# A change to a kernel

A Trainium2 kernel in raw Bass. Each change is traced through the code before it is run; then its result is given, and at the end why.

## The inputs

From the reference program:

~~~python
D_MODEL = 1024
BATCH = 1
SEQ = 256
DEPTH = 2
CHUNK = 64
N_A_LAYERS = DEPTH // 2
N_B_LAYERS = DEPTH - N_A_LAYERS
N_DENSE_LAYERS = (DEPTH + 1) // 2
N_MOE_LAYERS = DEPTH // 2
A_QK_DIM = 64
A_V_DIM = 2 * A_QK_DIM
A_HEADS = D_MODEL // (2 * A_QK_DIM)
A_QK_WIDTH = A_HEADS * 2 * A_QK_DIM
A_V_WIDTH = A_HEADS * A_V_DIM
B_HEAD_DIM = 64
B_Q_HEADS = D_MODEL // B_HEAD_DIM
B_KV_HEADS = 4
B_GROUP = B_Q_HEADS // B_KV_HEADS
WINDOW = 128
WINDOW_CHUNKS = WINDOW // CHUNK
BAND = WINDOW_CHUNKS * CHUNK
N_BUCKETS = 32
MAX_DISTANCE = 128
N_BIAS_HEADS = B_Q_HEADS
D_FF = 2816
N_EXPERTS = 8
TOP_K = 2
D_EXPERT = 3584
Q_BLOCK = 128
MOE_BLOCK = 256
ADA_SCALE = 0.5
EPS = 1e-6
NEG_INF = -1e30
kernel_name = "yoco_diffattn_swa_sink_moe_encoder"
_drawn_inputs = setup_inputs
def setup_inputs(seed: int = 0) -> dict:
    key = jax.random.key(seed)
    ks = iter(jax.random.split(key, 40))
    D = D_MODEL
    def w(shape, fan_in, scale=1.0):
        return jax.random.normal(next(ks), shape, jnp.float32) * (scale * fan_in ** -0.5)
    def gain(shape):
        return 1.0 + 0.05 * jax.random.normal(next(ks), shape, jnp.float32)
    def small(shape, s):
        return s * jax.random.normal(next(ks), shape, jnp.float32)
    return {
        "x": jax.random.normal(next(ks), (BATCH, SEQ, D), jnp.float32),
        "c": jax.random.normal(next(ks), (BATCH, D), jnp.float32),
        "ada_w": w((DEPTH, D, 6 * D), D, ADA_SCALE),
        "ada_b": small((DEPTH, 6 * D), 0.02),
        "norm_attn": gain((DEPTH, D)),
        "norm_ffn": gain((DEPTH, D)),
        "rel_bias": small((N_BUCKETS, N_BIAS_HEADS), 0.5),
        "a_w_qkv": w((N_A_LAYERS, D, 2 * A_QK_WIDTH + A_V_WIDTH), D),
        "a_q_norm": gain((N_A_LAYERS, A_QK_DIM)),
        "a_k_norm": gain((N_A_LAYERS, A_QK_DIM)),
        "a_lambda": small((N_A_LAYERS, 4, A_QK_DIM), 0.1),
        "a_subln": gain((N_A_LAYERS, A_V_DIM)),
        "a_w_o": w((N_A_LAYERS, A_V_WIDTH, D), A_V_WIDTH),
        "kv_ada_w": w((D, 2 * D), D, ADA_SCALE),
        "kv_ada_b": small((2 * D,), 0.02),
        "kv_norm": gain((D,)),
        "kv_w": w((D, 2 * B_KV_HEADS * B_HEAD_DIM), D),
        "kv_k_norm": gain((B_HEAD_DIM,)),
        "b_w_q": w((N_B_LAYERS, D, B_Q_HEADS * B_HEAD_DIM), D),
        "b_q_norm": gain((N_B_LAYERS, B_HEAD_DIM)),
        "b_sinks": small((N_B_LAYERS, B_Q_HEADS), 0.5),
        "b_w_o": w((N_B_LAYERS, B_Q_HEADS * B_HEAD_DIM, D), B_Q_HEADS * B_HEAD_DIM),
        "ffn_w_in": w((N_DENSE_LAYERS, D, 2 * D_FF), D),
        "ffn_w_out": w((N_DENSE_LAYERS, D_FF, D), D_FF),
        "moe_router_w": w((N_MOE_LAYERS, D, N_EXPERTS), D),
        "moe_router_b": small((N_MOE_LAYERS, N_EXPERTS), 0.01),
        "moe_w_in": w((N_MOE_LAYERS, N_EXPERTS, D, 2 * D_EXPERT), D),
        "moe_w_out": w((N_MOE_LAYERS, N_EXPERTS, D_EXPERT, D), D_EXPERT),
    }
def setup_inputs(seed=0):
    import zlib
    import numpy as np
    out = dict(_drawn_inputs(seed))
    spreads = {}
    factors = {'norm_attn': 3.619,
     'a_q_norm': 5.012,
     'a_k_norm': 6.124,
     'a_subln': 2.823,
     'kv_ada_b': 4.77,
     'kv_norm': 3.817,
     'kv_k_norm': 7.118,
     'b_q_norm': 8.0,
     'b_sinks': 8.0,
     'moe_router_b': 13.69}
    for name, (base, spread) in spreads.items():
        noise = np.random.default_rng([zlib.crc32(name.encode()), seed]).standard_normal(out[name].shape)
        drawn = base * np.exp(spread * noise) if base else spread * noise
        out[name] = __import__('jax').numpy.asarray(drawn.astype(out[name].dtype))
    for name, factor in factors.items():
        out[name] = (out[name] * factor).astype(out[name].dtype)
    return out
~~~

## The kernel

This version passes the check below. Parts that the changes do not touch are left out, as marked.

~~~python
import math
from contextlib import ExitStack
from itertools import islice
import concourse.bass as bass
import numpy as np
from concourse import mybir
ALU = mybir.AluOpType
ACT = mybir.ActivationFunctionType
AX = mybir.AxisListType.X
F32 = mybir.dt.float32
F32R = mybir.dt.float32r
I32 = mybir.dt.int32
P = 128
D = 1024
KT = D // P
TB = 2
# ... lines 17 to 20 left out
HEADS = 8
NBIAS = 16
D_FF = 2816
FC = 256
FF_STEPS = D_FF // FC
N_EXP = 8
D_EXP = 3584
EC = 512
E_STEPS = D_EXP // EC
# ... lines 30 to 36 left out
U_FF = U_WO + KT
FF_IN = KT // 2
FF_OUT = FC // P
U_KV = U_FF + FF_STEPS * (FF_IN + FF_OUT)
U_BQ = U_KV + KT // 2
U_BO = U_BQ + KT
U_MOE = U_BO + KT
E_IN = KT
E_OUT = EC // P
E_UNITS = E_IN + E_OUT
MOE_STEPS = N_EXP * E_STEPS
U_END = U_MOE + MOE_STEPS * E_UNITS
MOD0 = (0, 1, 2, 3, 4, 6)
MOD1 = (0, 1, 2, 3, 4, 5)
MODKV = (7, 8)
# ... lines 52 to 64 stand in the diff
SCALE_AT = (17, 19, 21, 23)
# ... lines 66 to 81 left out
DVE_EARLY = len(DVE_PIECES)
DVE_QKV = DVE_PIECES.index((3, 0))
DVE_FF = DVE_EARLY + LATE_PRODUCTS
MOD_READY_EARLY = 6
# ... lines 86 to 92 stand in the diff
    return 16 * (place // RAW_SLOTS + 1)
class Units:
    def __init__(self, first, turn=0, per_turn=0):
        assert per_turn % RAW_SLOTS == 0
        self.first, self.turn, self.per = first, turn, per_turn
    def raw(self, k):
        return ring(self.first + k) % RAW_SLOTS
    def split(self, k):
        return (self.first + k) % SPLIT_SLOTS
    def count(self, k):
        return self.turn * self.per + (self.first + k) if self.per else self.first + k
    def landed(self, k):
        n = 16 * (ring(self.first + k) // RAW_SLOTS + 1)
        return self.turn * (16 * self.per // RAW_SLOTS) + n if self.per else n
class Chain:
    def __init__(self, engine, sem):
        self.engine, self.sem, self.n, self.base = engine, sem, 0, None
# ... lines 110 to 113 left out
def trunk(nc, t):
    ctx = ExitStack()
    with ctx:
        def sb(name, shape, dtype=F32):
            return ctx.enter_context(nc.sbuf_tensor(name, shape, dtype))
        def sem(name):
            return ctx.enter_context(nc.semaphore(name))
# ... lines 121 to 123 left out
        MOD = sb("MOD", [P, 9, D])
        SHR = sb("SHR", [P, 4 * D + NBIAS])
        X = sb("X", [P, TB, D])
        H = sb("H", [P, TB, D])
        HT_HI = sb("HT_HI", [P, KT, TB * P], F32R)
        HT_LO = sb("HT_LO", [P, KT, TB * P], F32R)
# ... lines 130 to 132 left out
        W4 = sb("W4", [P, D])
        S = sb("S", [P, 2, 2, 256])
        CST = sb("CST", [P, CST_COLS])
# ... lines 136 to 144 left out
        ss = sb("ss", [P, TB, 16])
# ... lines 146 to 148 left out
        rt = sb("rt", [P, 8, TB * N_EXP])
        flag = sb("flag", [1, 1], I32)
        tokid = sb("tokid", [P, TB])
# ... lines 152 to 154 left out
        pick = sb("pick", [P, 4, TB * N_EXP])
        PS = ctx.enter_context(nc.psum_tensor("PS", [P, 8, 512], F32))
# ... lines 157 to 159 left out
        ident = CST[:, CST_IDENT:CST_IDENT + P]
        tri = CST[:, CST_TRI:CST_TRI + P]
        iota = CST[:, CST_IOTA:CST_IOTA + P]
# ... lines 163 to 197 left out
        XT_HI = HT_HI[:, 0:4, :].rearrange("p a (b s) -> p (a b) s", b=2)
        XT_LO = HT_LO[:, 0:4, :].rearrange("p a (b s) -> p (a b) s", b=2)
        def f32(ap):
            return ap.bitcast(F32)
# ... lines 202 to 205 left out
        w_used = sem("w_used")
# ... lines 207 to 210 left out
        mod_ready = sem("mod_ready")
# ... lines 212 to 217 left out
        cst_landed = sem("cst_landed")
# ... lines 219 to 247 left out
        attn = {}
# ... lines 249 to 251 left out
        x_new = sem("x_new")
# ... lines 253 to 283 left out
        sc_psum = sem("sc_psum")
# ... lines 285 to 290 stand in the diff
        e_at_psum, e_at_hi, e_at = sem("e_at_psum"), sem("e_at_hi"), sem("e_at")
        ey_ready = sem("ey_ready")
# ... lines 293 to 302 left out
        def overflow_flag(engine):
            engine.wait_ge(flag_ready, 1)
            return engine.value_load(flag[0:1, 0:1], min_val=0, max_val=1)
# ... lines 306 to 445 left out
        def _(pool):
# ... lines 447 to 506 left out
            def moe(p):
                pool.wait_ge(slots_ready, p + 1)
                gathered(XG, H_ROWS, slot_tok[:, 1:2], xg_landed)
                for e in range(N_EXP - 1):
                    if e + 2 < N_EXP:
                        pool.wait_ge(g_psum, N_EXP * p + e + 2)
                        gathered(XG, H_ROWS, slot_tok[:, e + 2:e + 3], xg_landed)
                    pool.wait_ge(ey_ready, N_EXP * p + e + 2)
                    if p and e == 0:
                        for i in range(TB):
                            pool.wait_ge(picked[i], 32)
                    pool.dma_start(Y_ROWS.ap()[e * P:(e + 1) * P, :], Y).then_inc(y_stored, 16)
                    pool.wait_ge(y_stored, 16 * ((N_EXP - 1) * p + e + 1))
                pool.wait_ge(rows_ready, p + 1)
                if p:
                    pool.wait_ge(x_picked, 2 * TB)
                for i in range(TB):
                    for k in range(2):
                        gathered(PICKED[i][k], Y_ROWS, tok_row[:, 2 * i + k:2 * i + k + 1], picked[i])
# ... lines 526 to 534 stand in the diff
        @block.scalar
        def _(act):
# ... lines 537 to 539 left out
            def hi(u, *units):
                for k in units:
                    act.wait_ge(w_landed[u.raw(k)], u.landed(k))
                    if u.first + k >= SPLIT_SLOTS:
                        act.wait_ge(w_used, u.count(k - SPLIT_SLOTS) + 1)
                    nc.scalar.activation(WHI[:, u.split(k), :], WRAW[:, u.raw(k), :], ACT.Copy
                                         ).then_inc(w_hi, 1)
# ... lines 547 to 555 left out
            def load_table(func):
                n = tables[0]
                tables[0] += 1
                nc.scalar.activation(rt[:, 7, n:n + 1], ones[:, 0:1], func)
            roots = [0]
            def root(ap):
                roots[0] += 1
                act.wait_ge(var_ready, roots[0])
                nc.scalar.activation(ap, ap, ACT.Sqrt).then_inc(root_ready, 1)
# ... lines 565 to 568 left out
            def mod_rows(slot, bank, halves_before):
                act.wait_ge(mod_sum, halves_before + 2)
                nc.scalar.activation(MOD[:, slot, :], pair(bank), ACT.Copy).then_inc(mod_ready, 2)
# ... lines 572 to 589 left out
            def attention(a, early=None, between=None):
# ... lines 591 to 613 left out
                                         scale=sm[:, n % S_BUFS, 8:9]).then_inc(sems["o_ready"], 1)
# ... lines 615 to 617 left out
                if a == "A":
                    act.wait_ge(w_used, U_WO)
                    for i in range(TB):
                        nc.scalar.activation(V[:, i, :], pair(4 + 2 * i), ACT.Copy).then_inc(v_copied, 1)
                for n in range(n_all):
# ... lines 623 to 625 left out
                    if n and a == "A":
# ... lines 627 to 640 stand in the diff
            act.dma_start(relb[:, :], t["rel_bias"]).then_inc(toep_in, 16)
            act.dma_start(onehot, t["onehot"]).then_inc(toep_in, 16)
            act.dma_start(X[:, :, :], x_v).then_inc(x_landed, 16)
            act.dma_start(CST[:, :], t["cst"]).then_inc(cst_landed, 16)
# ... lines 645 to 676 left out
            act.wait_ge(w_used, U_QKV + 2 * KT)
# ... lines 678 to 681 left out
            hi(u, 24, 25)
            transposed(4, lambda n: K[:, n // 2, (n % 2) * 512:(n % 2) * 512 + 512], 1, range(0, 4), qkt_psum)
            hi(u, 26, 27)
            load_table(ACT.Exp)
# ... lines 686 to 692 stand in the diff
            ht_his(1, scale=gcol[:, 2:3])
            hi(u, *range(28, 32))
            norm_root(0, 1)
            mod_rows(MOD0[3], 2, 4)
# ... lines 697 to 700 left out
            def f_silu(u, k):
                act.wait_ge(w_used, u.count(k) + 1)
# ... lines 703 to 723 left out
            f_silu(Units(U_FF), FF_IN - 1)
# ... lines 725 to 738 stand in the diff
            act.wait_ge(w_used, U_BQ)
            for i in range(TB):
                nc.scalar.activation(KV[:, i, :], PS[:, 4 + i, :], ACT.Copy).then_inc(kv_copied, 1)
# ... lines 742 to 755 left out
            act.wait_ge(w_used, U_BO)
# ... lines 757 to 761 left out
            nc.scalar.activation(wr_hi[:, :], wr[:, :], ACT.Copy).then_inc(wr_hi_ready, 1)
            norm_root(0, 5)
            hi(u, *range(16, 19))
# ... lines 765 to 783 stand in the diff
                    act.wait_ge(w_used, u.count(k) + 1)
                    nc.scalar.activation(ESIL, PS[:, 0, :], ACT.Silu).then_inc(e_silu, 1)
# ... lines 786 to 807 stand in the diff
                act.wait_ge(selt_psum, p + 1)
                nc.scalar.activation(SELT, PS[:, 7, 0:TB * P], ACT.Copy).then_inc(selt_ready, 1)
                with act.Fori(2, E_STEPS - 1) as j:
# ... lines 811 to 818 stand in the diff
        @block.vector
        def _(dve):
# ... lines 821 to 824 left out
            def lo(u, *units):
                for k in units:
                    dve.wait_ge(w_hi, u.count(k) + 1)
                    V_.tensor_tensor(WLO[:, u.split(k), :], WRAW[:, u.raw(k), :],
                                     f32(WHI[:, u.split(k), :]), ALU.subtract).then_inc(w_lo, 1)
# ... lines 830 to 936 left out
                                     bc(sm[:, n % S_BUFS, 8:10], 64), ALU.mult).then_inc(sems["o_ready"], 1)
# ... lines 938 to 962 left out
            V_.tensor_reduce(neglam[:, 0:2], lv[:, :, 0, :], axis=AX, op=ALU.add).then_inc(sq_read, 1)
# ... lines 964 to 966 left out
            V_.tensor_scalar(nx[:, :, 1:2], nx[:, :, 0:1], 1.0 / D, EPS, ALU.mult, ALU.add).then_inc(var_ready, 1)
# ... lines 968 to 970 left out
# ... lines 971 to 976 stand in the diff
# ... lines 977 to 980 left out
            dve.wait_ge(ada_pe, len(EARLY_PE))
# ... lines 982 to 992 left out
            def lo_and_products(k, n):
                lo(u, k)
                for piece in islice(rest, n):
                    early_product(piece)
# ... lines 997 to 1005 left out
            chain(V_.tensor_scalar(gcol[:, 2:3], gcol[:, 2:3], 1.0 - LAM_INIT, None, ALU.mult))
            def heads_of(ap, h):
                return ap.rearrange("p (h d) -> p h d", h=h)
# ... lines 1009 to 1019 stand in the diff
            dve.wait_ge(bias_landed, 16 * TOEP_HEADS)
            dve.wait_ge(bias_masked, 1)
            biased("A", 0)
# ... lines 1023 to 1063 left out
            def f_pair(it):
                u = Units(first + it * RAW_SLOTS)
                for b in range(2):
# ... lines 1067 to 1070 left out
                    lo(u, 6 * b + 4, 6 * b + 5)
                    late_products(FF_PRODUCTS[it * 2 + b] - 4)
# ... lines 1073 to 1083 stand in the diff
            residual(1, MOD0[5])
            for i in range(TB):
# ... lines 1086 to 1091 stand in the diff
                norm(i, MOD1[1], MOD[:, MOD1[0], :], 4)
            u = Units(U_BQ)
            lo(u, 0, 1)
# ... lines 1095 to 1120 left out
            V_.tensor_tensor(wr_lo[:, :], wr[:, :], f32(wr_hi[:, :]), ALU.subtract).then_inc(wr_ready, 1)
            dve.wait_ge(mod_ready, MOD_READY_EARLY + 2 * (LATE_SCALE_F + 1))
            fold(MOD1[4], MOD[:, MOD1[4], :], 5)
            dve.wait_ge(block_out, 4)
# ... lines 1125 to 1146 stand in the diff
            shape4 = [P, TB, N_EXP, N_EXP]
            above = W4[:, 0:128].rearrange("p (i e f) -> p i e f", i=TB, e=N_EXP)
            equal = W4[:, 128:256].rearrange("p (i e f) -> p i e f", i=TB, e=N_EXP)
# ... lines 1150 to 1168 left out
            V_.tensor_scalar(flag[:, :], small[0:1, 6:7], float(P), None, ALU.is_gt).then_inc(flag_ready, 1)
            def moe(p):
                steps0 = MOE_STEPS * p
                if p:
                    V_.tensor_scalar(rt[:, 5, :], rt[:, 5, :], -float(P), None, ALU.add).then_inc(pos_next, 1)
                    dve.wait_ge(pos_next, 1)
                for e in range(N_EXP):
# ... lines 1176 to 1185 stand in the diff
                    chain(V_.scalar_tensor_tensor(valid3, expert, float(N_EXP - 1), valid3, ALU.is_lt, ALU.mult))
# ... lines 1187 to 1193 stand in the diff
                        chain(V_.tensor_reduce(small[:, 8 + 2 * k:10 + 2 * k], part3, axis=AX, op=ALU.add))
# ... lines 1195 to 1200 stand in the diff
                                                  small[:, 8 + 2 * k + i:9 + 2 * k + i])
# ... lines 1202 to 1205 left out
                def selw():
                    e = N_EXP - 1
                    for i in range(TB):
                        V_.tensor_scalar(SELW[:, i, :], iota, pos[:, i, e:e + 1], wt[:, i, e:e + 1],
                                         ALU.is_equal, ALU.mult).then_inc(selw_ready, 1)
                def add_picked(n):
# ... lines 1212 to 1217 left out
                    V_.scalar_tensor_tensor(X[:, i, :], PICKED[i][k], tok_w[:, 2 * i + k:2 * i + k + 1], X[:, i, :],
                                            ALU.mult, ALU.add).then_inc(x_picked, 1)
                def slots():
                    dve.wait_ge(slots_psum, p + 1)
                    V_.tensor_copy(slot_tok[:, :], PS[:, 7, 0:N_EXP]).then_inc(slots_ready, 1)
                def y(e, last):
                    dve.wait_ge(w_used, last)
# ... lines 1225 to 1230 stand in the diff
                                     f32(XT_HI.rearrange("p k s -> p (k s)")), ALU.subtract).then_inc(xt_ready, 1)
                def act(s):
                    dve.wait_ge(e_silu, s + (steps0 + 1))
                    V_.tensor_tensor(EACT, ESIL, PS[:, 1, :], ALU.mult).then_inc(e_act, 1)
# ... lines 1235 to 1247 stand in the diff
                def steps(e, before=None):
                    turn = e * E_STEPS
                    step(Units(base, turn, E_UNITS) if not isinstance(e, int) else Units(base + turn * E_UNITS),
                         turn + 1, before)
                    with dve.Fori(1, E_STEPS - 1) as j:
                        step(Units(base, turn + j, E_UNITS), j + (turn + 1))
                def turn_over(e):
                    xt(e + 1)
                    last = e * E_STEPS + (E_STEPS - 1)
# ... lines 1257 to 1270 stand in the diff
                    turn_over(e)
                e = N_EXP - 1
                turn = e * E_STEPS
# ... lines 1274 to 1285 left out
                for half in range(2):
                    cols = slice(half * 512, half * 512 + 512)
                    V_.tensor_tensor(Y[:, cols], PS[:, 3 + half, :], MOD[:, MOD1[5], cols], ALU.mult
                                     ).then_inc((ey_half, ey_ready)[half], 1)
                for half in range(2):
                    cols = slice(half * 512, half * 512 + 512)
                    for i in range(TB):
# ... lines 1293 to 1301 stand in the diff
        @block.tensor
        def _(pe):
# ... lines 1304 to 1311 left out
            def block_products(u, k, i, bank):
                s, rows = u.split(k), slice(i * P, i * P + P)
# ... lines 1314 to 1344 left out
            def ht_transposes(src, parts):
                for i, half, ready, count in parts:
                    pe.wait_ge(ready, count)
                    for k in range(4 * half, 4 * half + 4):
                        at = (k % 2) * 256 + i * P
# ... lines 1350 to 1361 left out
            def keep_clock(bank, count):
                for _ in range(count):
                    mm(PS[:, bank, :], HT_HI[:, 0, 0:P], HT_HI[:, 0:2, :].rearrange("p k s -> p (k s)"))
# ... lines 1365 to 1385 left out
            def logits(a, *ns):
                sems = attn[a]
                for n in ns:
# ... lines 1389 to 1391 left out
                    for m in range(2):
                        rows = slice(m * 64, m * 64 + 64)
# ... lines 1394 to 1399 left out
            def attention(a, ahead):
                sems = attn[a]
                def transposes(n):
# ... lines 1403 to 1409 left out
                    for m in range(1 if a == "A" else 2):
                        for kt in range(i + 1):
                            at = m * 256 + kt * P
# ... lines 1413 to 1419 left out
                        pe.wait_ge(sems["o_ready"], n)
# ... lines 1421 to 1435 left out
                for n in range(n_all):
# ... lines 1437 to 1443 left out
                    if n:
# ... lines 1445 to 1450 stand in the diff
                products(n_all - 1)
# ... lines 1452 to 1456 left out
            pe.wait_ge(cst_landed, 16)
# ... lines 1458 to 1465 left out
            def early_piece(c, k):
# ... lines 1467 to 1469 left out
                for half in range(2):
                    done = mm(PS[:, 4 + half, :], condT[:, k:k + 1].broadcast_to([P, P]),
# ... lines 1472 to 1479 left out
            def mod_sums(used, slot, bank):
                pe.wait_ge(ada_used, used)
                for half in range(2):
                    mm(PS[:, bank + half, :], ones, MOD[:, slot, half * 512:half * 512 + 512]
                       ).then_inc(mod_sum, 1)
# ... lines 1485 to 1537 left out
            def f_out(u, k0, c, start, stop):
                split_ready(u, k0)
                s = u.split(k0)
                for i in range(TB):
                    rows = slice(c * 256 + i * P, c * 256 + i * P + P)
# ... lines 1543 to 1577 left out
            for i in range(TB):
                for c in range(2):
                    split_ready(u, c)
                    s, rows = u.split(c), slice(c * 256 + i * P, c * 256 + i * P + P)
# ... lines 1582 to 1585 left out
                    if i:
                        last.then_inc(w_used, 1)
                if i == 0:
# ... lines 1589 to 1599 stand in the diff
                split_ready(u, k)
                pe.wait_ge(ht_lo, 12 + k + 1)
                s = u.split(k)
                for kt in range(2):
                    cols, kk = slice(kt * 512, kt * 512 + 512), 2 * k + kt
                    for i in range(TB):
                        rows = slice(i * P, i * P + P)
                        last = split_mm(PS[:, 4 + i, :], HT_HI[:, kk, rows], HT_LO[:, kk, rows], WHI[:, s, cols],
# ... lines 1608 to 1613 stand in the diff
                pe.wait_ge(kdup_ready, 4)
                for b in range(2):
                    for j in (2 * b, 2 * b + 1):
                        for i in range(TB):
                            at = (j % 2) * 256 + i * P
# ... lines 1619 to 1628 left out
                logits("B", 0, 1)
# ... lines 1630 to 1635 stand in the diff
            ht_transposes(H, h_parts(5, BLOCKS[:2]))
            pe.wait_ge(x_new, 6)
            mod_sums(DVE_FF + KT, LATE_SLOTS[LATE_GATE_F], 6)
# ... lines 1639 to 1641 left out
            for k in range(KT):
                pe.wait_ge(ht_lo, 24 + k // 2 + 1)
                e = slice(k * N_EXP, (k + 1) * N_EXP)
# ... lines 1645 to 1655 stand in the diff
            mm(PS[:, 6, 8:16], ones, m0, True, False)
            mm(PS[:, 6, 8:16], tri, m1, False, True)
            mm(PS[:, 6, 16:24], ones, m0, True, False)
# ... lines 1659 to 1671 stand in the diff
                        for i in range(TB):
                            last = mm(PS[:, 7, e:e + 1], SEL[:, e, i, :], tokid[:, i:i + 1], i == 0, i == 1)
                    last.then_inc(slots_psum, 1)
                def gather(e):
                    pe.wait_ge(xg_landed, e * 16 + 16 * (N_EXP - 1) * p)
                    for k in range(KT):
                        last = nc.tensor.transpose(PS[:, 5 + k // 4, (k % 4) * P:(k % 4) * P + P],
                                                   XG[:, k * P:(k + 1) * P], ident)
                    last.then_inc(g_psum, 1)
                def e_in(u, ks):
                    for k in ks:
                        split_ready(u, k)
                        s = u.split(k)
                        start, stop = k == 0, k == KT - 1
                        gate, up = slice(0, 512), slice(512, 1024)
                        xh, xl = XT_HI[:, k, :], XT_LO[:, k, :]
                        mm(PS[:, 0, :], xh, WHI[:, s, gate], start, False)
                        mm(PS[:, 0, :], xh, WLO[:, s, gate], False, False)
                        mm(PS[:, 1, :], xh, WHI[:, s, up], start, False)
                        mm(PS[:, 1, :], xh, WLO[:, s, up], False, False)
                        mm(PS[:, 0, :], xl, WHI[:, s, gate], False, stop)
                        last = mm(PS[:, 1, :], xl, WHI[:, s, up], False, stop)
                        last.then_inc(w_used, 1)
# ... lines 1695 to 1699 left out
                def e_out(u, k0, s, start, stop):
                    pe.wait_ge(e_at, s + (steps0 + 1))
                    for c in range(4):
                        split_ready(u, k0 + c)
                        slot, rows = u.split(k0 + c), slice(c * P, (c + 1) * P)
# ... lines 1705 to 1709 left out
                        last.then_inc(w_used, 1)
                def step(u, s, start, stop, e=None):
                    pe.wait_ge(e_act, s + steps0)
                    e_in(u, range(0, 4))
                    e_transposes(s - 1)
                    e_in(u, range(4, 8))
                    if start:
                        pe.wait_ge(ey_ready, e + (N_EXP * p + 1))
# ... lines 1718 to 1745 stand in the diff
                e_transposes(MOE_STEPS - 1)
                e_out(u, 0, MOE_STEPS - 1, False, True)
                pe.wait_ge(selt_ready, p + 1)
                for half in range(2):
                    pe.wait_ge((ey_half, ey_ready)[half], (p + 1, N_EXP * (p + 1) + 1)[half])
# ... lines 1751 to 1758 stand in the diff
_INS = ["x", "c", "ada_w", "ada_b", "norm_attn", "norm_ffn", "rel_bias", "a_w_qkv", "a_q_norm", "a_k_norm",
# ... lines 1760 to 1797 left out
~~~

## The check

Each version is built for the chip and then run in the instruction-level simulator with its race detector on. The run must end, and the outputs must be finite and agree with the reference within bounds. A version can fail by a data race, a semaphore race, a deadlock, NaN or inf, wrong values, a read of memory that it has not written, or a refusal by the build. The simulator fills memory that was never written with NaN and refuses most reads of bytes that still belong to an earlier tile.

## Change 1, to the kernel above

~~~diff
--- before.py
+++ after.py
@@ -52,13 +52,13 @@
 ADA_EARLY = 3
 LATE_SLOTS = MODKV + (MOD0[5],) + MOD1
 LATE_SHIFT_F, LATE_SCALE_F, LATE_GATE_F = 6, 7, 8
-FF_PRODUCTS = (6, 6, 6, 6, 6, 6, 7, 7, 7, 7)
+FF_PRODUCTS = (7, 7, 7, 7, 7, 7, 6, 6, 6, 4)
 FF_SUMS = {2: 0, 3: 1, 4: 2, 6: 3, 7: 4, 9: 5}
 LATE_PRODUCTS = (LATE_SCALE_F + 1) * KT
 assert sum(FF_PRODUCTS) == LATE_PRODUCTS
 CST_IDENT, CST_TRI, CST_IOTA, CST_ONES, CST_LOWER = 0, 128, 256, 384, 512
 CST_COLS = 512 + N_EXP * N_EXP
-EARLY_PE = ((0, 3), (0, 6), (0, 7))
+EARLY_PE = ((0, 3), (0, 7))
 SCALE_F0 = 4
 SCALE_PE = tuple((SCALE_F0, k) for k in range(4, KT))
 GATE_AT = tuple(range(4, 20, 2))
@@ -86,7 +86,7 @@
 TOEP_COPIES = 32
 TOEP_HEADS = P // TOEP_COPIES
 BIAS_COLS = 2 * P + 1
-SCALE_STEPS = (((0, None), (1, 4), (3, 5), (4, 6), (6, 7)), ((9, None), (10, 4), (11, 5), (12, 6), (14, 7)))
+SCALE_STEPS = (((0, None), (1, 4), (3, 5), (4, 6), (6, 7)), ((8, None), (9, 4), (10, 5), (11, 6), (12, 7)))
 def ring(unit):
     return PLACE[unit] if unit < U_MOE else len(RING) + unit - U_MOE
 def landed_at(place):
@@ -285,6 +285,9 @@
         picked = [sem(f"picked{i}") for i in range(TB)]
         sel_ready = sem("sel_ready")
         g_psum = sem("g_psum")
+        g_half = sem("g_half")
+        xt_first = sem("xt_first")
+        xt_half = sem("xt_half")
         xt_hi = sem("xt_hi")
         xt_ready = sem("xt_ready")
         e_silu, e_act = sem("e_silu"), sem("e_act")
@@ -526,9 +529,9 @@
             for i in range(TB):
                 pool.wait_ge(h_ready, 20 + 2 * (i + 1))
                 pool.dma_start(H_ROWS.ap()[i * P:(i + 1) * P, :], H[:, i, :]).then_inc(h_stored, 16)
-            over = overflow_flag(pool)
             pool.wait_ge(h_stored, 16 * TB)
             moe(0)
+            over = overflow_flag(pool)
             with pool.If(over > 0):
                 moe(1)
                 pool.nop()
@@ -627,14 +630,15 @@
                         copy_o(n - 1)
                     if n == 1 and a == "B":
                         transposed(10, lambda n: Q[:, 1, n * 512:n * 512 + 512], 3, (6, 7), qkt_psum)
-                    if n == 8 and a == "A":
+                    if n == 7 and a == "A":
                         row_half(0)
-                    if n == 13:
+                    if n == 9 and a == "A":
+                        act.wait_ge(attn["A"]["o_ready"], HEADS)
+                        o_squares(0)
+                    if n == 14:
                         load_table(ACT.Sqrt)
-                        if a == "A":
-                            act.wait_ge(attn["A"]["o_ready"], HEADS)
-                            o_squares(0)
                 if a == "A":
+                    root(ss[:, 0, 0:8])
                     copy_o(n_all - 1)
             def o_squares(i):
                 nc.scalar.activation(MOD[:, i, :], Q[:, i, :], ACT.Square).then_inc(sq_ready, 1)
@@ -686,7 +690,6 @@
             attention("A")
             act.wait_ge(attn["A"]["o_ready"], TB * HEADS)
             o_squares(1)
-            root(ss[:, 0, 0:8])
             row_half(1)
             mod_rows(MOD0[2], 4, 2)
             root(ss[:, 1, 0:8])
@@ -725,14 +728,15 @@
             first = U_FF + FF_IN
             for it in range((FF_STEPS - 1) // 2):
                 f_pair(it)
+            u = Units(U_KV - FF_OUT)
+            hi(u, 0, 1)
             f_at(FF_STEPS)
-            u = Units(U_KV - FF_OUT)
-            hi(u, *range(0, 6))
+            hi(u, *range(2, 6))
             load_table(ACT.Sqrt)
             norm_root(0, 3)
             mod_rows(LATE_SLOTS[LATE_SHIFT_F], 0, 2 * (ADA_EARLY + LATE_SHIFT_F))
             norm_root(1, 4)
-            mod_rows(LATE_SLOTS[LATE_SCALE_F], 2, 2 * (ADA_EARLY + LATE_SCALE_F))
+            mod_rows(LATE_SLOTS[LATE_SCALE_F], 6, 2 * (ADA_EARLY + LATE_SCALE_F))
             ht_his(3)
             u = Units(U_BQ)
             hi(u, 0, 1)
@@ -765,19 +769,24 @@
             norm_root(1, 6)
             mod_rows(LATE_SLOTS[LATE_GATE_F], 6, 2 * (ADA_EARLY + LATE_GATE_F))
             ht_his(6)
-            hi(u, *range(19, 22))
-            load_table(ACT.Exp)
+            hi(u, 19)
             act.wait_ge(r_by_expert, 1)
             nc.scalar.activation(by_expert, PS[0:N_EXP, 4, 0:TB * P], ACT.Copy).then_inc(r_sbuf, 1)
+            load_table(ACT.Exp)
+            hi(u, 20, 21)
             act.wait_ge(r_shift, 1)
             nc.scalar.activation(rt[:, 3, :], rt[:, 3, :], ACT.Exp).then_inc(r_exp, 1)
             load_table(ACT.Silu)
             def moe(p):
                 steps0 = MOE_STEPS * p
-                def xt(e, last=None):
+                def xt_of_first():
+                    for half, done in enumerate((g_half, g_psum)):
+                        act.wait_ge(done, (p if half == 0 else N_EXP * p) + 1)
+                        nc.scalar.activation(XT_HI[:, 4 * half:4 * half + 4, :].rearrange("p k s -> p (k s)"),
+                                             PS[:, 5 + half, :], ACT.Copy).then_inc((xt_first, xt_hi)[half], 1)
+                def xt(e, last):
                     act.wait_ge(g_psum, e + (N_EXP * p + 1))
-                    if not isinstance(e, int):
-                        act.wait_ge(w_used, last)
+                    act.wait_ge(w_used, last)
                     nc.scalar.activation(XT_HI.rearrange("p k s -> p (k s)"), pair(5), ACT.Copy
                                          ).then_inc(xt_hi, 1)
                 def silu(u, k):
@@ -786,22 +795,30 @@
                 def at(s):
                     act.wait_ge(e_at_psum, s + (steps0 + 1))
                     nc.scalar.activation(AT_HI[:, :], PS[:, 2, :], ACT.Copy).then_inc(e_at_hi, 1)
-                def step(u, s):
-                    hi(u, *range(0, 7))
+                def step(u, s, split=0):
+                    hi(u, *range(split, 7))
                     at(s - 1)
                     hi(u, *range(7, 12))
                     silu(u, 7)
+                def turn_over(e):
+                    last = e * E_STEPS + (E_STEPS - 1)
+                    u = Units(base, last, E_UNITS) if not isinstance(e, int) else Units(base + last * E_UNITS)
+                    xt(e + 1, u.count(-E_OUT))
+                    step(u, e * E_STEPS + E_STEPS)
                 base = U_MOE + p * MOE_STEPS * E_UNITS
-                xt(0)
+                xt_of_first()
                 hi(Units(base), *range(0 if p else 6, 8))
                 base += E_IN
+                hi(Units(base), *range(0, 5))
                 silu(Units(base), -1)
-                with act.Fori(0, N_EXP - 1) as e:
+                step(Units(base), 1, 5)
+                with act.Fori(1, E_STEPS - 1) as j:
+                    step(Units(base, j, E_UNITS), j + 1)
+                turn_over(0)
+                with act.Fori(1, N_EXP - 1) as e:
                     with act.Fori(0, E_STEPS - 1) as j:
                         step(Units(base, e * E_STEPS + j, E_UNITS), e * E_STEPS + j + 1)
-                    u = Units(base, e * E_STEPS + (E_STEPS - 1), E_UNITS)
-                    xt(e + 1, u.count(-E_OUT))
-                    step(u, e * E_STEPS + E_STEPS)
+                    turn_over(e)
                 e = N_EXP - 1
                 step(Units(base + e * E_STEPS * E_UNITS), e * E_STEPS + 1)
                 step(Units(base + (e * E_STEPS + 1) * E_UNITS), e * E_STEPS + 2)
@@ -811,8 +828,8 @@
                     step(Units(base, e * E_STEPS + j, E_UNITS), j + (e * E_STEPS + 1))
                 hi(Units(base + (MOE_STEPS - 1) * E_UNITS), *range(0, 4))
                 at(MOE_STEPS - 1)
+            moe(0)
             over = overflow_flag(act)
-            moe(0)
             with act.If(over > 0):
                 moe(1)
                 act.nop()
@@ -971,6 +988,10 @@
             chain(V_.reciprocal(nx[:, :, 1:2], nx[:, :, 1:2]))
             dve.wait_ge(mod_sum, 2)
             fold(MOD0[1], pair(6), 1)
+            dve.wait_ge(cst_landed, 16)
+            chain(V_.tensor_tensor(MOD[:, 5, 0:P], ident, iota, ALU.mult))
+            chain(V_.tensor_reduce(tokid[:, 0:1], MOD[:, 5, 0:P], axis=AX, op=ALU.add))
+            V_.tensor_scalar(tokid[:, 1:2], tokid[:, 0:1], float(P), None, ALU.add).then_inc(ey_ready, 1)
             for n in range(KT + 2, 2 * KT - len(EARLY_PE)):
                 early_product(n)
             dve.wait_ge(toep_mm, NBIAS // TOEP_HEADS)
@@ -1009,11 +1030,15 @@
             for i in range(TB):
                 head_norm(i, 1, 16, 64, W4[:, :], [(heads_of(Q[:, i, :], 16), heads_of(pair(4 + 2 * i), 16), 0, 16)],
                           qk_norm)
-            for k in range(14, 20):
-                lo_and_products(k, (k in GATE_AT) + (k in SCALE_AT))
-            for i in range(TB):
+            def k_norm(i):
                 head_norm(i, 3, 16, 64, W4[:, :], [(heads_of(K[:, i, :], 16), heads_of(pair(2 * i), 16), 0, 16)],
                           qk_norm)
+            for k in range(14, 18):
+                lo_and_products(k, (k in GATE_AT) + (k in SCALE_AT))
+            k_norm(0)
+            lo(u, 18)
+            k_norm(1)
+            lo_and_products(19, (18 in GATE_AT) + (19 in SCALE_AT))
             for k in range(20, 24):
                 lo_and_products(k, k in SCALE_AT)
             lo(u, 24, 25)
@@ -1073,11 +1098,12 @@
                     f_act(it * 2 + (b + 2))
             for it in range((FF_STEPS - 1) // 2):
                 f_pair(it)
+            u = Units(U_KV - FF_OUT)
+            lo(u, 0, 1)
             f_at(FF_STEPS)
-            u = Units(U_KV - FF_OUT)
-            lo(u, *range(0, 6))
             dve.wait_ge(mod_ready, MOD_READY_EARLY + 2 * LATE_SHIFT_F)
             fold(MODKV[1], MOD[:, MODKV[1], :], 3)
+            lo(u, 2)
             dve.wait_ge(block_out, 2)
             residual(0, MOD0[5])
             dve.wait_ge(w_used, U_KV)
@@ -1086,6 +1112,7 @@
                 rms(i, 5 + i)
                 norm(i, MODKV[1], MOD[:, MODKV[0], :], 3)
             ht_los(3)
+            lo(u, 3, 4, 5)
             fold(MOD1[1], MOD[:, MOD1[1], :], 4)
             dve.wait_ge(ht_psum, 16)
             for i in range(TB):
@@ -1125,22 +1152,18 @@
             residual(0, MOD1[2])
             rms(0, 7)
             norm(0, MOD1[4], MOD[:, MOD1[3], :], 5)
-            lo(u, 16)
             dve.wait_ge(w_used, U_MOE)
             residual(1, MOD1[2])
-            lo(u, 17)
+            lo(u, 16)
             rms(1, 8)
             norm(1, MOD1[4], MOD[:, MOD1[3], :], 5)
-            lo(u, 18)
+            lo(u, 17)
             ht_los(6)
-            lo(u, *range(19, 22))
+            lo(u, 18, 19)
             def tok_e(n):
                 return rt[:, n, :].rearrange("p (i e) -> p i e", i=TB)
             logits, rank, mask, ex, wt, pos = (tok_e(n) for n in range(6))
             small = rt[:, 6, :]
-            chain(V_.tensor_tensor(W4[:, 256:384], ident, iota, ALU.mult))
-            chain(V_.tensor_reduce(tokid[:, 0:1], W4[:, 256:384], axis=AX, op=ALU.add))
-            V_.tensor_scalar(tokid[:, 1:2], tokid[:, 0:1], float(P), None, ALU.add).then_inc(ey_ready, 1)
             dve.wait_ge(r_logits, 1)
             chain(V_.tensor_tensor(logits, PS[:, 5, 0:16].rearrange("p (i e) -> p i e", i=TB),
                                    rb[:, :].unsqueeze(1).broadcast_to([P, TB, N_EXP]), ALU.add))
@@ -1176,10 +1199,12 @@
                     for i in range(TB):
                         V_.tensor_scalar(SEL[:, e, i, :], iota, pos[:, i, e:e + 1], mask[:, i, e:e + 1],
                                          ALU.is_equal, ALU.mult).then_inc(sel_ready, 1)
+                if not p:
+                    lo(Units(U_BQ), 20, 21)
+                rank2, wt2, pos2 = rt[:, 1, :], rt[:, 4, :], rt[:, 5, :]
+                at, share, part, valid = pick[:, 0, :], pick[:, 1, :], pick[:, 2, :], pick[:, 3, :]
+                at3, part3, valid3 = (v.rearrange("p (i e) -> p i e", i=TB) for v in (at, part, valid))
                 def rows():
-                    rank2, wt2, pos2 = rt[:, 1, :], rt[:, 4, :], rt[:, 5, :]
-                    at, share, part, valid = pick[:, 0, :], pick[:, 1, :], pick[:, 2, :], pick[:, 3, :]
-                    at3, part3, valid3 = (v.rearrange("p (i e) -> p i e", i=TB) for v in (at, part, valid))
                     expert = iota[:, 0:N_EXP].unsqueeze(1).broadcast_to([P, TB, N_EXP])
                     chain(V_.tensor_scalar(valid, pos2, 0.0, None, ALU.is_ge))
                     chain(V_.scalar_tensor_tensor(valid, pos2, float(P), valid, ALU.is_lt, ALU.mult))
@@ -1187,7 +1212,8 @@
                     chain(V_.scalar_tensor_tensor(at3, expert, float(P), pos, ALU.mult, ALU.add))
                     chain(V_.tensor_tensor(at, at, valid, ALU.mult))
                     chain(V_.tensor_tensor(share, wt2, valid, ALU.mult))
-                    for k in range(2):
+                def rows_of(*ks):
+                    for k in ks:
                         chain(V_.scalar_tensor_tensor(part, rank2, float(k), share, ALU.is_equal, ALU.mult))
                         chain(V_.tensor_reduce(small[:, 12 + 2 * k:14 + 2 * k], part3, axis=AX, op=ALU.add))
                         chain(V_.scalar_tensor_tensor(part, rank2, float(k), at, ALU.is_equal, ALU.mult))
@@ -1195,6 +1221,7 @@
                         for i in range(TB):
                             chain(V_.tensor_copy(tok_w[:, 2 * i + k:2 * i + k + 1],
                                                  small[:, 12 + 2 * k + i:13 + 2 * k + i]))
+                def row_numbers():
                     for k in range(2):
                         for i in range(TB):
                             last = V_.tensor_copy(tok_row[:, 2 * i + k:2 * i + k + 1],
@@ -1225,6 +1252,13 @@
                     if not isinstance(e, int) or e or p:
                         dve.wait_ge(y_stored, e * 16 + 16 * (N_EXP - 1) * p)
                     V_.tensor_tensor(Y, pair(3), MOD[:, MOD1[5], :], ALU.mult).then_inc(ey_ready, 1)
+                def xt_of_first():
+                    for half, done in enumerate((xt_first, xt_hi)):
+                        dve.wait_ge(done, (p if half == 0 else N_EXP * p) + 1)
+                        ks = slice(4 * half, 4 * half + 4)
+                        V_.tensor_tensor(XT_LO[:, ks, :].rearrange("p k s -> p (k s)"), PS[:, 5 + half, :],
+                                         f32(XT_HI[:, ks, :].rearrange("p k s -> p (k s)")), ALU.subtract
+                                         ).then_inc((xt_half, xt_ready)[half], 1)
                 def xt(e):
                     dve.wait_ge(xt_hi, e + (N_EXP * p + 1))
                     V_.tensor_tensor(XT_LO.rearrange("p k s -> p (k s)"), pair(5),
@@ -1235,13 +1269,13 @@
                 def at_lo(s):
                     dve.wait_ge(e_at_hi, s + (steps0 + 1))
                     V_.tensor_tensor(AT_LO[:, :], PS[:, 2, :], f32(AT_HI[:, :]), ALU.subtract).then_inc(e_at, 1)
-                def step(u, s, before=None):
+                def step(u, s, before=None, split=0):
                     if before is not None:
                         lo(u, *range(0, 5))
                         y(before, u.count(0))
                         lo(u, 5, 6)
                     else:
-                        lo(u, *range(0, 7))
+                        lo(u, *range(split, 7))
                     at_lo(s - 1)
                     lo(u, *range(7, 12))
                     act(s)
@@ -1257,14 +1291,23 @@
                     step(Units(base, last, E_UNITS) if not isinstance(e, int) else Units(base + last * E_UNITS),
                          last + 1)
                 base = U_MOE + p * MOE_STEPS * E_UNITS
-                xt(0)
-                slots()
+                xt_of_first()
                 lo(Units(base), *range(0 if p else 6, 8))
                 base += E_IN
+                lo(Units(base), *range(0, 5))
                 act(0)
-                rows()
-                selw()
-                steps(0)
+                slots()
+                step(Units(base), 1, None, 5)
+                for j in range(1, E_STEPS - 1):
+                    step(Units(base + j * E_UNITS), j + 1)
+                    if j == 1:
+                        rows()
+                    elif j in (2, 3):
+                        rows_of(j - 2)
+                    elif j == 4:
+                        row_numbers()
+                    else:
+                        selw()
                 turn_over(0)
                 with dve.Fori(1, N_EXP - 1) as e:
                     steps(e, e - 1)
@@ -1293,9 +1336,9 @@
                         dve.wait_ge(sc_psum, 2 * TB * p + TB * half + i + 1)
                         V_.tensor_tensor(X[:, i, cols], X[:, i, cols], PS[:, SCATTER[i] + half, :], ALU.add
                                          ).then_inc(out_ready, 1)
-            over = overflow_flag(dve)
             dve.wait_ge(mod_ready, MOD_READY_EARLY + 2 * (LATE_GATE_F + 1))
             moe(0)
+            over = overflow_flag(dve)
             with dve.If(over > 0):
                 moe(1)
                 dve.nop()
@@ -1445,6 +1488,8 @@
                         products(n - 1)
                     if a == "A":
                         scale_pieces(n)
+                    elif 2 <= n < HEADS:
+                        keep_clock(7, 1)
                 if a == "B":
                     pe.wait_ge(sems["biased"], n_all)
                     ht_transposes(Q, [(0, half, sems["o_ready"], HEADS) for half in range(2)])
@@ -1589,11 +1634,10 @@
                     last.then_inc(block_out, 1)
             pe.wait_ge(mod_ready, MOD_READY_EARLY + 2 * LATE_SHIFT_F)
             mod_sums(DVE_FF - KT, LATE_SLOTS[LATE_SHIFT_F], 0)
-            mod_sums(DVE_FF, LATE_SLOTS[LATE_SCALE_F], 2)
-            pe.wait_ge(mod_ready, MOD_READY_EARLY + 2 * (LATE_SCALE_F + 1))
+            pe.wait_ge(x_new, 4)
+            mod_sums(DVE_FF, LATE_SLOTS[LATE_SCALE_F], 6)
+            pe.wait_ge(mod_ready, MOD_READY_EARLY + 2 * (LATE_SHIFT_F + 1))
             ht_transposes(H, h_parts(3, BLOCKS[:2]))
-            pe.wait_ge(x_new, 4)
-            keep_clock(6, 8)
             ht_transposes(H, h_parts(3, BLOCKS[2:]))
             u = Units(U_KV)
             for k in range(KT // 2):
@@ -1608,6 +1652,7 @@
                                         WLO[:, s, cols], kk == 0, kk == KT - 1)
                 last.then_inc(w_used, 1)
             ht_transposes(H, h_parts(4))
+            pe.wait_ge(mod_ready, MOD_READY_EARLY + 2 * (LATE_SCALE_F + 1))
             pe.wait_ge(kv_copied, TB)
             def kbt_transposes():
                 pe.wait_ge(ht_lo, 20)
@@ -1630,6 +1675,7 @@
             project_by_block(Units(U_BQ), 4, 16,
                              {(0, 1): kbt_transposes, (1, 5): first_queries, (1, 6): first_logits})
             logits("B", 2)
+            keep_clock(5, 14)
             attention("B", 3)
             ht_transposes(Q, [(1, half, attn["B"]["o_ready"], HEADS + 4 * half + 4) for half in range(2)])
             project_by_block(Units(U_BO), 4, 20, {})
@@ -1645,11 +1691,13 @@
                 last = split_mm(PS[0:N_EXP, 4, 0:TB * P], wr_hi[:, e], wr_lo[:, e], HT_HI[:, k, :], HT_LO[:, k, :],
                                 k == 0, k == KT - 1)
             last.then_inc(r_by_expert, 1)
+            keep_clock(3, 4)
             pe.wait_ge(r_sbuf, 1)
             for i in range(TB):
                 last = nc.tensor.transpose(PS[:, 5, i * N_EXP:(i + 1) * N_EXP], by_expert[:, i * P:(i + 1) * P],
                                            ident[0:N_EXP, 0:N_EXP])
             last.then_inc(r_logits, 1)
+            keep_clock(3, 8)
             pe.wait_ge(mask_ready, 1)
             m0, m1 = rt[:, 2, 0:N_EXP], rt[:, 2, N_EXP:2 * N_EXP]
             mm(PS[:, 6, 0:8], tri, m0)
@@ -1659,13 +1707,16 @@
             mm(PS[:, 6, 16:24], ones, m1, False, True).then_inc(pos_psum, 1)
             def moe(p):
                 steps0 = MOE_STEPS * p
+                if not p:
+                    keep_clock(3, 8)
                 pe.wait_ge(sel_ready, TB * N_EXP * p + TB)
                 def gather_first():
                     for k in range(KT):
                         out = PS[:, 5 + k // 4, (k % 4) * P:(k % 4) * P + P]
                         for i in range(TB):
                             last = mm(out, H[:, i, k * P:(k + 1) * P], SEL[:, 0, i, :], i == 0, i == 1)
-                    last.then_inc(g_psum, 1)
+                        if k % 4 == 3:
+                            last.then_inc((g_half, g_psum)[k // 4], 1)
                 def slots():
                     pe.wait_ge(sel_ready, TB * N_EXP * (p + 1))
                     for e in range(N_EXP):
@@ -1718,28 +1769,37 @@
                     e_out(u, 8, s - 1, start, stop)
                 base = U_MOE + p * MOE_STEPS * E_UNITS
                 gather_first()
+                pe.wait_ge(xt_half, p + 1)
+                e_in(Units(base), range(0, 4))
+                pe.wait_ge(xt_ready, N_EXP * p + 1)
+                e_in(Units(base), range(4, 8))
                 slots()
-                pe.wait_ge(xt_ready, N_EXP * p + 1)
-                e_in(Units(base), range(0, 8))
                 base += E_IN
                 def expert(e):
-                    if not (isinstance(e, int) and e == N_EXP - 1):
+                    if not isinstance(e, int):
                         gather(e + 1)
                     turn = e * E_STEPS
                     u = Units(base, turn, E_UNITS) if not isinstance(e, int) else Units(base + turn * E_UNITS)
                     step(u, turn + 1, True, False, e)
-                    if isinstance(e, int):
+                    if isinstance(e, int) and e == 0:
+                        gather(1)
+                    elif isinstance(e, int):
                         pe.wait_ge(selw_ready, TB * (p + 1))
                         for i in range(TB):
                             last = nc.tensor.transpose(PS[:, 7, i * P:(i + 1) * P], SELW[:, i, :], ident)
                         last.then_inc(selt_psum, 1)
                     with pe.Fori(1, E_STEPS - 1) as j:
                         step(Units(base, turn + j, E_UNITS), j + (turn + 1), False, False)
-                with pe.Fori(0, N_EXP - 1) as e:
+                def turn_over(e):
+                    pe.wait_ge(xt_ready, e + (N_EXP * p + 2))
+                    last = e * E_STEPS + (E_STEPS - 1)
+                    u = Units(base, last, E_UNITS) if not isinstance(e, int) else Units(base + last * E_UNITS)
+                    step(u, e * E_STEPS + E_STEPS, False, True)
+                expert(0)
+                turn_over(0)
+                with pe.Fori(1, N_EXP - 1) as e:
                     expert(e)
-                    pe.wait_ge(xt_ready, e + (N_EXP * p + 2))
-                    u = Units(base, e * E_STEPS + (E_STEPS - 1), E_UNITS)
-                    step(u, e * E_STEPS + E_STEPS, False, True)
+                    turn_over(e)
                 e = N_EXP - 1
                 expert(e)
                 u = Units(base + (MOE_STEPS - 1) * E_UNITS)
@@ -1751,8 +1811,8 @@
                     cols = slice(half * 512, half * 512 + 512)
                     for i in range(TB):
                         mm(PS[:, SCATTER[i] + half, :], SELT[:, i * P:(i + 1) * P], Y[:, cols]).then_inc(sc_psum, 1)
+            moe(0)
             over = overflow_flag(pe)
-            moe(0)
             with pe.If(over > 0):
                 moe(1)
                 pe.nop()
~~~

### Trace

1. Hunks in order.
- `FF_PRODUCTS` reweighted (sum 42+18+4=64); `EARLY_PE` loses (0,6), length 2.
- `SCALE_STEPS` second row moves from n=9..14 to n=8..12; ScalarE `row_half(0)` moves from n=8 to n=7.
- New semaphores `g_half`, `xt_first`, `xt_half`.
- All four engines read `overflow_flag` after `moe(0)`.
- ScalarE attention: `o_squares(0)` at n=9, Sqrt table at n=14, `root(ss[:,0,0:8])` before the last `copy_o`.
- FFN tail: `hi`/`lo` of units 0,1 before `f_at`; scale rows read from banks 6,7.
- Router: `hi`/`lo` 19..21 reordered; `xt_of_first`; expert 0 peeled on ScalarE and TensorE.
- VectorE: `tokid` built early through `MOD[:,5,0:P]`; `k_norm` interleaved; `lo(u,3,4,5)` moved after `ht_los(3)`; `rows` split in three.
- TensorE: scale `mod_sums` to bank 6 after `x_new>=4`; `mod_ready` waits moved; `keep_clock` on banks 7, 5, 3; `gather_first` in halves; `slots()` and `gather(1)` later.

2. `tokid` scratch. `dve.wait_ge(cst_landed, 16)` orders `ident` and `iota`. `MOD` slot 5 is outside `MOD0 = (0,1,2,3,4,6)` and is `MOD1[5]`, a late slot. Its accumulation is VectorE work far later, and the scratch read sits in a `chain`. `ey_ready` still receives one initial increment, so TensorE's `e + (N_EXP*p+1)` is unchanged. Other early uses of slot 5 are not printed.

3. `EARLY_PE`. The loop `range(KT+2, 2*KT - len(EARLY_PE))` now runs 10..13, and `wait_ge(ada_pe, len(EARLY_PE))` follows the length. `DVE_PIECES` is left out.

4. `k_norm` interleave. `GATE_AT` = 4,6,..,18 and `SCALE_AT` holds 17,19. Before: k=18 gave 1 product, k=19 gave 1. After: `lo(u,18)` gives 0 and unit 19 gives 1+1=2. The total is preserved, and the `w_lo` order is still 14..19.

5. Sqrt inside attention A. `load_table(ACT.Sqrt)` at n=14 only preloads; the Trainium skill, "ScalarE: Activation LUTs", says the compiler back end places a load before any activation needing one. The `root` order stays `ss[:,0]` then `ss[:,1]`, so `roots[0]` counts match. Deadlock question: `root` waits `var_ready` before `copy_o(15)`. VectorE must produce it without `o_ready` 16; `o_squares(0)` came at n=9, and the VectorE consumer is left out.

6. FFN tail and split slots. With `u = Units(U_KV - FF_OUT)`, units 0,1 are the last FFN-out units and 2..5 the four KV units. VectorE `lo(u,3,4,5)` now follows `ht_los(3)`. TensorE KV step k=0 needs unit 2 and `ht_lo>=13`; k=1 needs unit 3, which comes after `ht_los(3)` with no dependence on TensorE beyond the transposes. `dve.wait_ge(ht_psum,16)` refers to those transposes (parts 3, counts 13..16), issued before KV. ScalarE `hi(u,2..5)` precedes `ht_his(3)`. No cycle among these lines.

7. Scale sums in banks 6,7. Banks 4..7 hold the FFN output; `residual(1)` reads pair 6. TensorE now waits `x_new>=4` before `mod_sums(...,6)`, the wait that previously guarded `keep_clock(6,8)` there. `x_new` 4 needs `w_used>=U_KV`, already issued, so it is reachable. Shift sums in banks 0,1: index 6 sets `mod_ready` to 6+2·7=20, and TensorE waits `6+2*(6+1)=20` before `ht_transposes` overwrite them. Scale rows raise it to 22.

8. Is anything writing banks 6,7 before 22? The printed KV matmuls use `PS[:,4+i,:]`, banks 4,5. The wait for 22 sits after `ht_transposes(H, h_parts(4))` and before the Q projection into banks 4..7. The transposes' bank expression is left out; `(k%2)*256` with k to 7 spans four banks, and the old 22-wait covered banks 2,3. ScalarE order: `norm_root(1,4)`, `mod_rows` (needs `mod_sum`), `ht_his(3)`. `norm_root(1,4)` needs VectorE `rms(1)`, after `residual(1)`. TensorE's `mod_sums` needs `ada_used>=DVE_FF`, done in the FFN pairs. Reachable. VectorE `fold(MOD1[1])` uses index 4, covered by the wait for 18.

9. `keep_clock(5,14)` after `logits("B",2)`. Banks 4,5 held block 0 of the Q projection, 6,7 block 1. `first_queries` at (1,5) consumes normed block-0 queries, which suggests bank 5 had been read by VectorE; its wait is left out. Attention B's own banks are also left out; later TensorE writes follow in program order.

10. `keep_clock(7,1)` for n=2..7 in attention B. Bank 7 holds block 1 queries until VectorE norms them. ScalarE at n==1 runs `transposed(10, Q[:,1,...], 3, (6,7), qkt_psum)`. Is (6,7) a bank pair or piece indices? Before attention A the same argument is `range(0,4)` and the lambda takes n, giving slices of `Q`/`K`; whether the argument names the PSUM banks is not printed. TensorE's n=2 write follows `products(1)`, which waits `o_ready` ≥ n and probabilities from ScalarE for n=1. Whether that comes after ScalarE's copy at n==1 is not decidable: the copy is issued after the n=1 exponent. The deciding lines are left out.

11. `keep_clock(3,·)` at the router. Bank 3 last held `HT` transposes. The loop waits `ht_lo >= 24 + k//2 + 1`, reaching 28 at k=7, so VectorE's reads and the ScalarE copies before them are complete. ScalarE reads bank 4, a different bank. The next user is `e_out` (banks 3,4) with `start`, in TensorE order. The p=1 pass skips it through `if not p`.

12. First gather in halves. TensorE increments `g_half` at k=3 (bank 5) and `g_psum` at k=7 (bank 6). ScalarE reads bank 5 at `g_half>=p+1` while TensorE writes bank 6; VectorE reads bank 5 at `xt_first`, while ScalarE reads bank 6. Each bank has one engine at a time. `XT_HI[:,0:4,:]` is 512 columns, one bank. Bank 6 position reads finish before `sel_ready`. `g_psum`, `xt_hi`, `xt_ready` still count one per expert.

13. `slots()` later. TensorE: `e_in(0..7)`, `slots`, `step(1)`, `gather(1)`. VectorE: `lo(base,0..4)`, `act(0)`, `slots`, `step(1,split=5)`. ScalarE `hi(base,0..4)` before `silu` needs `w_used` for unit minus `SPLIT_SLOTS`; these come from `e_in` units provided `SPLIT_SLOTS>=5`. The old `step` did `hi(u,0..6)` while TensorE consumed 0..3 only, then waited on `at`; the value is left out. `lo(U_BQ,20,21)` precedes `xt_of_first`, matching `hi(u,20,21)`; `hi` 20,21 precedes the Exp, `lo` 18,19 precedes `r_logits`. `gather(1)` waits `xg_landed>=16`, fed by Pool after `slots_ready`, which VectorE raises before `step(1)`. It overwrites banks 5,6 after `xt_ready>=1`. Pool's second gather waits `g_psum>=2`, raised by `gather(1)`.

14. Peeled loops. `E_STEPS=7`: j=1..5 gives `rows`, `rows_of(0)`, `rows_of(1)`, `row_numbers`, `selw`, each once. Steps 1..6, `turn_over(0)` 7, on all three engines. `u.count(-E_OUT)` for int e has `per=0`: base+72−4, equal to the old turn·12+base−4. In the loop e=1..6 `gather(e+1)` runs; e=7 takes the `SELW` branch. For p=1, `at`/`share` rewrites are VectorE-only; `tok_row` rewrite ordering against Pool's picks rests on left-out lines, later than before.

15. Flag moved. Each engine still waits `flag_ready>=1`, and `flag` is written once.

16. Weighing. No printed line yields a certain fault; counts, peeled loops and bank handovers agree. The riskiest new access is `keep_clock(7,1)` in attention B, whose guard is not printed; next is the scale sum in bank 6, closed by `pe.wait_ge(x_new, 4)` and the wait for 22. The forecast is a pass, with a PSUM race on bank 7 or 5 as the main alternative.

Verdict before the run: it passes the check (chance of passing: 57 in 100).

### Result

The version passed the check. It also gave the right result on a Trainium2 chip.

## Why change 1 passed

A near version failed with a data race:

~~~text
PsumBankConflict: PSUM bank conflict (core 0): Activation READ(PS) and the earlier PE WRITE(PS) both use PSUM bank 6, partitions 0-31, and nothing orders them: the earlier instruction is PE instruction #1482 and engine Activation is only synchronized with PE instructions through #1466.
Prior Instruction I-8045 :  PE Matmult out=[dt.float32@PS_set+3072:[[4096, 128], [1, 512]]] in=[dt.float32r@HT_HI_set:[[2048, 128], [1, 512]], dt.float32r@HT_HI_set:[[2048, 128], [1, 128]]] start_tensor_calc=True stop_tensor_calc=True tile_size=(128, 128) tile_position=(0, 0) 
[cut]
~~~

From that version to this one:

~~~diff
--- before.py
+++ after.py
@@ -1489,4 +1489,6 @@
                     if a == "A":
                         scale_pieces(n)
+                    elif 2 <= n < HEADS:
+                        keep_clock(7, 1)
                 if a == "B":
                     pe.wait_ge(sems["biased"], n_all)
@@ -1637,5 +1639,4 @@
             pe.wait_ge(mod_ready, MOD_READY_EARLY + 2 * (LATE_SHIFT_F + 1))
             ht_transposes(H, h_parts(3, BLOCKS[:2]))
-            keep_clock(6, 8)
             ht_transposes(H, h_parts(3, BLOCKS[2:]))
             u = Units(U_KV)
@@ -1675,4 +1676,5 @@
                              {(0, 1): kbt_transposes, (1, 5): first_queries, (1, 6): first_logits})
             logits("B", 2)
+            keep_clock(5, 14)
             attention("B", 3)
             ht_transposes(Q, [(1, half, attn["B"]["o_ready"], HEADS + 4 * half + 4) for half in range(2)])
@@ -1690,4 +1692,5 @@
                                 k == 0, k == KT - 1)
             last.then_inc(r_by_expert, 1)
+            keep_clock(3, 4)
             pe.wait_ge(r_sbuf, 1)
             for i in range(TB):
@@ -1695,4 +1698,5 @@
                                            ident[0:N_EXP, 0:N_EXP])
             last.then_inc(r_logits, 1)
+            keep_clock(3, 8)
             pe.wait_ge(mask_ready, 1)
             m0, m1 = rt[:, 2, 0:N_EXP], rt[:, 2, N_EXP:2 * N_EXP]
@@ -1704,4 +1708,6 @@
             def moe(p):
                 steps0 = MOE_STEPS * p
+                if not p:
+                    keep_clock(3, 8)
                 pe.wait_ge(sel_ready, TB * N_EXP * p + TB)
                 def gather_first():
~~~

The weakest place was the move of the scale sums from banks 2,3 to banks 6,7. TensorE now issues `mod_sums(DVE_FF, LATE_SLOTS[LATE_SCALE_F], 6)` after `pe.wait_ge(x_new, 4)`. ScalarE copies `pair(6)` in `mod_rows(LATE_SLOTS[LATE_SCALE_F], 6, ...)`, which raises `mod_ready` from 20 to 22. TensorE's next wait asks only for `MOD_READY_EARLY + 2 * (LATE_SHIFT_F + 1)` = 6 + 14 = 20. The wait for 22 comes after `ht_transposes(H, h_parts(4))`. Between the sums and that wait, TensorE must not write bank 6 or 7 unless the write is ordered after ScalarE's copy.

The change keeps this by deleting `keep_clock(6, 8)`. The near version kept it. Its message names a matmul into `PS_set+3072` (6 × 512, bank 6) with both inputs from `HT_HI`, which is the `keep_clock` form, and an Activation read synchronized only through #1466, earlier than #1482. The message is cut before it prints the reader. The scale `mod_rows` reads `pair(6)` here and waits on `mod_sum` alone, and the gap fits it: two parts of four transposes and eight `keep_clock` matmuls, at one instruction each, make the 16 instructions from #1466 to #1482. Before the change the call was safe: the sums sat in banks 2,3, a wait for 22 preceded it, and `x_new >= 4` covered bank 6.

The rule comes from the message and from the Trainium skill, "PSUM — Partial Sum Buffer": two engines on one bank and quadrant at once collide and the reader mostly gets wrong data. The dummy products could also overwrite the sums before the copy. The near version on a chip: not run.

The trace in hindsight. Steps 7 and 8 decided it: step 7 found `x_new >= 4` guarding the sums, and step 8 asked what writes banks 6,7 before `mod_ready` reaches 22 and found no printed writer. The trace named `keep_clock(6,8)` only as the earlier user of that wait, not its deletion as the line that keeps the window clear. Step 16 ranked `keep_clock(7,1)` first; the race detector found nothing there, nor at `keep_clock(5,14)`. Steps 2, 3, 5, 8, 9, 10, 13 and 14 rested on left-out lines; the pass settles those doubts for this version, step 14's only if the `over > 0` branch ran.

To carry over. When a PSUM result moves to another bank, or the wait for its reader moves later, list every TensorE write to that bank up to the wait, warm-up matmuls such as `keep_clock` included.
